# A change to a kernel

A Trainium2 kernel in Tile. Each change is traced through the code before it is run; then its result is given, and at the end why.

## The inputs

From the reference program:

~~~python
D_MODEL = 1024
BATCH = 1
SEQ = 512
DEPTH = 2
GRID_W = 64
CTX_LEN = 256
N_EVEN = (DEPTH + 1) // 2
N_ODD = DEPTH // 2
LAST_EVEN = (DEPTH - 1) - (DEPTH - 1) % 2
EPS = 1e-6
N_MOD = 9
D_FF = 2816
A_HEADS = D_MODEL // 256
A_HEAD_DIM = 64
A_V_DIM = 2 * A_HEAD_DIM
A_WIDTH = A_HEADS * A_V_DIM
Q_BLOCK = 128
ROPE_BASE = 10000.0
ROPE_FREQS = A_HEAD_DIM // 4
B_GROUPS = D_MODEL // 256
B_GROUP_CH = 128
B_WIDTH = B_GROUPS * B_GROUP_CH
B_CHUNK = 128
Q_COLS = A_HEADS * 2 * A_HEAD_DIM
K_COLS = A_HEADS * 2 * A_HEAD_DIM
V_COLS = A_HEADS * A_V_DIM
Z_COLS = 2 * B_WIDTH
IN_COLS = Q_COLS + K_COLS + V_COLS + Z_COLS
MIX_WIDTH = A_WIDTH + B_WIDTH
C_GROUPS = 4
C_GROUP_CH = D_MODEL // C_GROUPS
kernel_name = "hybrid_diffattn_gmlp_fnet_macaron_dit"
_first_inputs = setup_inputs
_narrow_inputs = setup_inputs
~~~

The reference program's inputs, by name, type and shape:

~~~text
x: float32 [1, 512, 1024]
c: float32 [1, 1024]
ctx: float32 [1, 256, 1024]
c_ctx: float32 [1024]
ada_w: float32 [2, 1024, 9216]
ada_b: float32 [2, 9216]
ffn_w_gu: float32 [2, 2, 1024, 5632]
ffn_w_down: float32 [2, 2, 2816, 1024]
mix_w_in: float32 [1, 1024, 2560]
mix_w_out: float32 [1, 1024, 1024]
diff_lambda: float32 [1, 4, 64]
diff_subln_g: float32 [1, 128]
sgu_norm_g: float32 [1, 4, 128]
sgu_norm_b: float32 [1, 4, 128]
sgu_w: float32 [1, 4, 128, 128]
sgu_b: float32 [1, 4, 128]
fourier_w_out: float32 [1, 1024, 1024]
fourier_b_out: float32 [1, 1024]
final_norm_g: float32 [1024]
~~~

## The kernel

This version passes the check below. Parts that the changes do not touch are left out, as marked.

~~~python
from contextlib import ExitStack, contextmanager
from functools import partial
import numpy as np
import concourse.bass as bass
import concourse.tile as tile
from concourse import mybir
from concourse._compat import with_exitstack
from concourse.masks import make_identity
F32 = mybir.dt.float32
F32R = mybir.dt.float32r
BF16 = mybir.dt.bfloat16
AF = mybir.ActivationFunctionType
ALU = mybir.AluOpType
AX = mybir.AxisListType
PSUM = bass.MemoryType.PSUM
P = 128
D = 1024
KD = D // P
T = 512
TC = 256
DFF = 2816
NJ = DFF // P
NMOD = 9
EPS = 1e-6
LAM_INIT = 0.2
SLOTS, TEMPS, WEIGHTS, KEPT = 56, 7, 3, 3
TAIL_FIRST, TAIL_SPLIT = 6, 4
NORM_AT, MOD_AT = 2, 3
DOWN_AT = (0, 0, 0, 0, 3, 0)
ADA0 = dict(early=4, late=4, first_down=2, down=1, ctx=1)
ADA1 = dict(begin=2, end=20, a=2.2, b=3)
FILL = (1.3, 0.5)
EXPAND_AT = (0, 1, 2, 5)
OUT_W_AT = (2, 2, 3, 4, 5, 6, 7, 7)
@with_exitstack
def kernel_body(ctx, tc, a):
    nc = tc.nc
    cpool = ctx.enter_context(tc.tile_pool(name="cpool", bufs=1))
    spool = ctx.enter_context(tc.tile_pool(name="spool", bufs=SLOTS))
    wpool = ctx.enter_context(tc.tile_pool(name="wpool", bufs=WEIGHTS))
    pairs = ctx.enter_context(tc.tile_pool(name="pairs", bufs=2, space=PSUM))
    singles = ctx.enter_context(tc.tile_pool(name="singles", bufs=4, space=PSUM))
    tpool_ = ctx.enter_context(tc.tile_pool(name="tpool_", bufs=TEMPS))
    def slot(shape, dtype, name):
        return spool.tile(shape, dtype, tag="s", name=name)
    def temp(shape, dtype, name):
        return tpool_.tile(shape, dtype, tag="t", name=name)
    ident = cpool.tile([P, P], F32, name="ident")
    make_identity(nc, ident)
    ones_d = cpool.tile([P, P], F32, name="ones_d")
    warm = cpool.tile([P, 1], F32, name="warm")
    ones_e = cpool.tile([P, P], F32, name="ones_e")
    nc.vector.memset(ones_d, 1.0 / D)
    nc.vector.memset(ones_e, 1.0 / P)
    eps_t = cpool.tile([P, 1], F32, name="eps_t")
    nc.vector.memset(eps_t, EPS)
    eps_p = cpool.tile([P, P], F32, name="eps_p")
    nc.vector.memset(eps_p, EPS)
    NV = 2 * 72 + 8 + 8 + 1
    vecs = cpool.tile([P, NV], F32, name="vecs")
    ab = [vecs[:, l * 72:(l + 1) * 72] for l in range(2)]
    fb = vecs[:, 144:152]
    fng = vecs[:, 152:160]
    subg = vecs[:, 160:161]
    modx = [cpool.tile([P, 72], F32, name=f"modx{l}") for l in range(2)]
    modc = cpool.tile([P, 40], F32, name="modc")
    lam = cpool.tile([P, 1], F32, name="lam")
    g08 = cpool.tile([P, 1], F32, name="g08")
    mfb = cpool.tile([P, 8], F32, name="mfb")
    uid = [0]
    def nm(s):
        uid[0] += 1
        return f"{s}_{uid[0]}"
    DVE, ACT, SP = mybir.EngineType.DVE, mybir.EngineType.Activation, mybir.EngineType.SP
    def mark(*engines):
        traced = nc.cur_bb.bb.instructions
        return [next(i for i in reversed(traced) if i.engine == e) for e in engines or (DVE, ACT)]
    @contextmanager
    def behind(last):
        with ExitStack() as st:
            for i in last or ():
                st.enter_context(tc.issue_after(i))
            yield
    fill_in = []
    def bank(name):
        if fill_in:
            return fill_in[0]
        return singles.tile([P, 512], F32, tag="ps", name=nm(name))
    def banks(name):
        return pairs.tile([P, 2, 512], F32, tag="pp", name=nm(name))
    def halves(n, name):
        return [t[:, q:q + 256] for t in [bank(name) for _ in range(n // 2)] for q in (0, 256)]
    def ends(q, k, nk):
        return k == 0 and q % 2 == 0, k == nk - 1 and q % 2 == 1
    def split(src, shape, mk, name):
        hi = mk(shape, F32R, nm(name + "h"))
        lo = mk(shape, F32R, nm(name + "l"))
        nc.scalar.copy(hi, src)
        nc.vector.tensor_tensor(lo, src, hi.bitcast(F32), ALU.subtract)
        return hi, lo
    def load_w(src, shape, keep=False, pin=None):
        n = int(np.prod(shape[1:]))
        if keep:
            assert n <= 512
            raw = wpool.tile([P, 512], F32, tag="rk", name=nm("rk"), bufs=KEPT)
            wl = slot([P, 512], F32R, nm("ws"))
            wh = slot([P, 512], F32R, nm("ws"))
        else:
            wl = wpool.tile([P, 1024], F32R, tag="wl", name=nm("wl"))
            wh = wpool.tile([P, 1024], F32R, tag="wh", name=nm("wh"))
            raw = wpool.tile([P, 1024], F32, tag="raw", name=nm("raw"))
        out = []
        for t in (raw, wh, wl):
            t = t[:, :n]
            if len(shape) == 3:
                t = t.rearrange("p (k c) -> p k c", k=shape[1])
            out.append(t)
        raw, wh, wl = out
        nc.sync.dma_start(raw, src)
        nc.scalar.copy(wh, raw)
        with behind(pin):
            nc.vector.tensor_tensor(wl, raw, wh.bitcast(F32), ALU.subtract)
        return wh, wl
    def mm3(ps, w, x, first, last):
        nc.tensor.matmul(ps, w[0], x[0], start=first, stop=False)
        nc.tensor.matmul(ps, w[1], x[0], start=False, stop=False)
        nc.tensor.matmul(ps, w[0], x[1], start=False, stop=last)
    def rsqrt(v, w, eps=EPS, mk=None):
        r0 = (mk or temp)([P, w], F32, nm("r0"))
        va = temp([P, w], F32, nm("va"))
        sq = temp([P, w], F32, nm("rq"))
        nc.scalar.activation(r0, v, AF.Abs_reciprocal_sqrt, bias=eps_t)
        nc.vector.tensor_scalar(va, v, eps, None, ALU.add)
        nc.scalar.activation(sq, r0, AF.Square)
        nc.vector.scalar_tensor_tensor(sq, sq, -0.5, va, ALU.mult, ALU.mult)
        nc.vector.scalar_tensor_tensor(r0, sq, 1.5, r0, ALU.add, ALU.mult)
        return r0
    class Norm:
        def __init__(self, w):
            self.w, self.acc, self.last = w, None, None
        def add(self, x, last=False):
            sq = temp([P, self.w], F32, nm("sq"))
            nc.scalar.activation(sq, x, AF.Square)
            if self.acc is None:
                self.acc = sq
                nc.scalar.activation(warm, sq[:, 0:1], AF.Abs_reciprocal_sqrt, bias=eps_t)
            elif last:
                self.last = sq
            else:
                nc.vector.tensor_tensor(self.acc, self.acc, sq, ALU.add)
        def rstd(self, mk=None):
            ps = bank("nps")[:, :self.w]
            if self.last is not None:
                nc.tensor.matmul(ps, ones_d, self.acc, start=True, stop=False)
                nc.tensor.matmul(ps, ones_d, self.last, start=False, stop=True)
            else:
                nc.tensor.matmul(ps, ones_d, self.acc, start=True, stop=True)
            self.r = rsqrt(ps, self.w, mk=mk)
    def modulated(x, r, scale1, shift, hi, lo, w):
        t = temp([P, w], F32, nm("mt"))
        nc.vector.scalar_tensor_tensor(t, x, scale1, r, ALU.mult, ALU.mult)
        nc.scalar.activation(hi, t, AF.Identity, bias=shift)
        nc.vector.scalar_tensor_tensor(lo, t, shift, hi.bitcast(F32), ALU.add, ALU.subtract)
    class Ada:
        def __init__(self, pool, loaded=True):
            self.pool = pool
            self.cb = pool.tile([P, D], F32, tag="cb", name=nm("cb"), bufs=1)
            if loaded:
                nc.sync.dma_start(self.cb, a["cb"])
                nc.scalar.activation(self.cb, self.cb, AF.Silu)
            self.ccb = None
        def ctx(self):
            self.ccb = self.pool.tile([P, D], F32, tag="ccb", name=nm("ccb"), bufs=1)
            nc.sync.dma_start(self.ccb, a["ccb"])
            nc.scalar.activation(self.ccb, self.ccb, AF.Silu)
        def load(self, l, i):
            w = self.pool.tile([P, D], F32, tag="aw", name=nm("aw"))
            nc.sync.dma_start(w, a["adaT"][l, i])
            return w
        def dot(self, w, out, c):
            junk = self.pool.tile([P, D], BF16, tag="junk", name=nm("junk"), bufs=1)
            nc.vector.scalar_tensor_tensor(junk, w, 1.0, c, ALU.mult, ALU.mult, accum_out=out)
        def one(self, l, i, with_c=False):
            w = self.load(l, i)
            self.dot(w, modx[l][:, i:i + 1], self.cb)
            if with_c:
                self.dot(w, modc[:, i:i + 1], self.ccb)
        def fin(self, dst, l, j, k=None):
            s = slice(8 * j, 8 * j + 8) if k is None else slice(8 * j + k, 8 * j + k + 1)
            one = 1.0 if j in (1, 4, 7) else 0.0
            nc.vector.scalar_tensor_tensor(dst[:, s], dst[:, s], one, ab[l][:, s], ALU.add, ALU.add)
            if j in (2, 8):
                nc.vector.tensor_scalar(dst[:, s], dst[:, s], 0.5, None, ALU.mult)
    def col(m, j, k):
        return m[:, 8 * j + k:8 * j + k + 1]
    xs = [cpool.tile([P, T], F32, name=f"x{k}") for k in range(KD)]
    def hpair(k):
        return (slot([P, T], F32R, nm(f"hh{k}")), slot([P, T], F32R, nm(f"hl{k}")))
    def hview(h, s):
        return (h[0][:, s], h[1][:, s])
    SEG = [slice(0, 256), slice(256, 512)]
    FULL = slice(0, T)
    def residual(ps, xt, gt):
        nc.vector.scalar_tensor_tensor(xt, ps, gt, xt, ALU.mult, ALU.add)
    def down(wsrc, k0, nk, outs, hook=None):
        for m in range(KD):
            w = load_w(wsrc(m, k0, nk), [P, nk, P])
            for xt, yt, gt, wd in outs:
                ps = bank("dps")[:, :wd]
                for i in range(nk):
                    mm3(ps, (w[0][:, i], w[1][:, i]), yt(k0 + i), i == 0, i == nk - 1)
                residual(ps, xt(m), gt(m))
            if hook is not None:
                hook(m)
    def tail_w(wsrc, k0, nk):
        return [load_w(wsrc(m, k0, nk), [P, nk, P], True) for m in range(KD)]
    calls = [0]
    def down_tails(ws, k0, nk, tails, first=None):
        pending = late = None
        norm_at = DOWN_AT[calls[0]]
        calls[0] += 1
        for ti, (xt, yt, gt, wd, (each, rstd, end)) in enumerate(tails):
            if first is not None and first[ti] is not None:
                first[ti](pending[0])
                pending[1](0, TAIL_FIRST)
                late = partial(pending[1], TAIL_FIRST, KD)
                pending = None
                if len(first) > len(tails):
                    first[-1]()
            if pending is not None:
                late = partial(pending[1], TAIL_SPLIT, KD)
            for m0 in (0, 4):
                if m0 and ti == len(tails) - 1:
                    for m in range(4, KD):
                        ps = (bank("dps") if m < 6 else banks("dps")[:, 0])[:, :wd]
                        for i in range(nk):
                            mm3(ps, (ws[m][0][:, i], ws[m][1][:, i]), yt(k0 + i), i == 0, i == nk - 1)
                        residual(ps, xt(m), gt(m))
                        each(m)
                    if late is not None:
                        late()
                    break
                ps = halves(4, "dps")
                for i in range(nk):
                    for q in range(4):
                        w = ws[m0 + q]
                        mm3(ps[q], (w[0][:, i], w[1][:, i]), yt(k0 + i), *ends(q, i, nk))
                    if m0 == 0 and i == norm_at and pending is not None:
                        pending[0]()
                for q in range(4):
                    residual(ps[q], xt(m0 + q), gt(m0 + q))
                for q in range(4):
                    each(m0 + q)
                if m0 == 0 and pending is not None:
                    pending[1](0, TAIL_SPLIT)
            else:
                if late is not None:
                    late()
            pending = (rstd, end)
        return pending
    def kept(src):
        ws = [load_w(src[:, b * 4:b * 4 + 4], [P, 4, P], True) for b in range(2)]
        return lambda k: (ws[k // 4][0][:, k % 4], ws[k // 4][1][:, k % 4])
    def first_w(l, i):
        return [kept(a["wgu"][2 * l + i, j, q]) for j in range(2) for q in range(2)]
    def ffn(l, i, h, gate, tails, chunks, mid=None, ctx=None, extra=None, start=None, w1=None, ahead=None, between=None):
        li = 2 * l + i
        acts, actc = {}, {}
        def evac(g, u, wd, hi, lo):
            s = temp([P, wd], F32, nm("sil"))
            nc.scalar.activation(s, g, AF.Silu)
            p = temp([P, wd], F32, nm("prod"))
            nc.vector.tensor_tensor(p, s, u, ALU.mult)
            nc.scalar.copy(hi, p)
            nc.vector.tensor_tensor(lo, p, hi.bitcast(F32), ALU.subtract)
        def act_tiles(j):
            if j not in acts:
                acts[j] = (slot([P, T], F32R, nm("ah")), slot([P, T], F32R, nm("al")))
            return acts[j]
        def gu_x(j, w, sg, hook=None):
            wd = sg.stop - sg.start
            g = bank("g")[:, :wd]
            u = bank("u")[:, :wd]
            for o, ww in ((g, w[0]), (u, w[1])):
                for k in range(KD):
                    mm3(o, ww(k), hview(h[k], sg), k == 0, k == KD - 1)
                    if hook is not None and o is u and k == NORM_AT:
                        hook()
            hi, lo = act_tiles(j)
            evac(g, u, wd, hi[:, sg], lo[:, sg])
        pins = []
        def at_mid(mid, k):
            if k == MOD_AT:
                mid[0]()
                mid[1]()
                pins.extend(mark())
        def gu_first(nj, sg, weights, before=None, after=None):
# ... lines 298 to 313 left out
        def gu_c(j, w, hook=None):
            b = bank("gc").rearrange("p (a t) -> p a t", a=2)
            for i, ww in enumerate(w):
                for k in range(KD):
                    mm3(b[:, i], ww(k), hcv(k), k == 0, k == KD - 1)
                    if hook is not None and i == 1 and k == NORM_AT:
                        hook()
            t = slot([P, 2, TC], F32R, nm("ac"))
            actc[j] = t
            evac(b[:, 0], b[:, 1], TC, t[:, 0], t[:, 1])
        def wgu(j):
            out = []
            for q in range(2):
                w = load_w(a["wgu"][li, j, q], [P, KD, P])
                out.append(lambda k, w=w: (w[0][:, k], w[1][:, k]))
            return out
        def wsrc(m, k0, nk):
            return a["wdn"][li, m][:, k0:k0 + nk]
        def hcv(k):
            return ctx["h"][k][:, 0], ctx["h"][k][:, 1]
        def yc(k):
            return actc[k][:, 0], actc[k][:, 1]
        if start is not None:
            gu_first(4, FULL, *start)
            j1 = 4
        else:
            def weights(k):
                return lambda i: w1[i](k)
            gu_first(2, SEG[0], weights, after=lambda k: at_mid(mid, k))
            gu_first(2, SEG[1], weights)
            j1 = 2
        last = len(chunks) - 1
        for ci, (c0, cn) in enumerate(chunks):
            if ci == last:
                with behind(mark(DVE, ACT, SP) if li == 0 else None):
                    ws = tail_w(wsrc, c0, cn)
            for j in range(max(j1, c0), c0 + cn):
                with behind(pins if j < 4 else None):
                    w = wgu(j)
                if j == NJ - 1:
                    if ctx is not None:
                        gu_c(j, w)
                    gu_x(j, w, SEG[0])
                    first = [None] * (len(tails) - 1) + [partial(gu_x, j, w, SEG[1])]
                    if between is not None:
                        first.append(between)
                else:
                    gu_x(j, w, FULL)
                    if ctx is not None and ci > 0:
                        gu_c(j, w)
                    first = None
                if j == NJ - 3:
                    wn = ahead()
                if extra is not None:
                    extra(j)
            if ci < last:
                outs = [(lambda m: xs[m], lambda k: acts[k], gate, T)]
                if ctx is not None and ci > 0:
                    outs.append((cx, yc, ctx["gate"], TC))
                down(wsrc, c0, cn, outs, hook=None if extra is None else lambda m: extra(ci, m))
            if ctx is not None and ci == 1:
                for b0, bn in chunks[:1]:
                    for j in range(b0, b0 + bn):
                        gu_c(j, wgu(j))
                        extra(-1)
                    down(wsrc, b0, bn, [(cx, yc, ctx["gate"], TC)])
        tl = []
        for kind, aft in tails:
            if kind == "ctx":
                tl.append((cx, yc, ctx["gate"], TC, aft))
            else:
                tl.append((lambda m, sg=kind: xs[m][:, sg], lambda k, sg=kind: hview(acts[k], sg), gate,
                           kind.stop - kind.start, aft))
        return down_tails(ws, *chunks[-1], tl, first), wn
    def next_h(l, js, segs):
        h = []
        tails = []
        for sg in segs:
            wd = sg.stop - sg.start
            n = Norm(wd)
            def each(m, n=n, sg=sg):
                n.add(xs[m][:, sg])
            def rstd(n=n):
                n.rstd()
            def end(a=0, b=KD, n=n, sg=sg, wd=wd):
                if not h:
                    h.extend(hpair(k) for k in range(KD))
                for k in range(a, b):
                    hi, lo = hview(h[k], sg)
                    modulated(xs[k][:, sg], n.r, col(modx[l], js + 1, k), col(modx[l], js, k), hi, lo, wd)
            tails.append((sg, (each, rstd, end)))
        return h, tails
    rtok = cpool.tile([P, 4, 2], F32, name="rtok")
    def fourier_h(segs):
        h = []
        tails = []
        for sg in segs:
            n = Norm(256)
            def scaled(a=0, b=KD, sg=sg):
                if not h:
                    h.extend(hpair(k) for k in range(KD))
                for k in range(a, b):
                    hi, lo = hview(h[k], sg)
                    s1 = col(modx[1], 4, k)
                    nc.scalar.activation(hi, xs[k][:, sg], AF.Copy, scale=s1)
                    nc.vector.scalar_tensor_tensor(lo, xs[k][:, sg], s1, hi.bitcast(F32), ALU.mult, ALU.subtract)
            def each(m, n=n, sg=sg, scaled=scaled):
                n.add(xs[m][:, sg])
                if sg.start:
                    scaled(m, m + 1)
            def rstd(n=n, sg=sg):
                ps = bank("nps")[:, :4]
                for i in range(2):
                    nc.tensor.matmul(ps[:, 2 * i:2 * i + 2], n.acc[:, i * P:i * P + P], ones_d[:, 0:2], start=True, stop=True)
                r = rsqrt(ps, 4)
                t0 = sg.start // P
                nc.vector.tensor_copy(rtok[:, t0:t0 + 2], r.rearrange("p (t c) -> p t c", t=2))
            def end(a=0, b=KD, sg=sg, scaled=scaled):
                if not sg.start:
                    scaled(a, b)
            tails.append((sg, (each, rstd, end)))
        return h, tails
    st0 = ExitStack()
    apool = st0.enter_context(tc.tile_pool(name="apool", bufs=2))
    crow = wpool.tile([P, D], F32, tag="raw", name="crow")[0:1]
    nc.sync.dma_start(crow, a["cb"][0:1])
    for k in range(KD):
        nc.sync.dma_start(xs[k], a["xT"][:, k])
    nc.sync.dma_start(vecs, a["vecs"])
    nc.scalar.activation(crow, crow, AF.Silu)
    ada = Ada(apool, False)
    cps = []
    for b in range(2):
        cps.append(bank("cb"))
        nc.tensor.matmul(cps[b], ones_d[0:1], crow[:, b * 512:b * 512 + 512], start=True, stop=True)
    nc.scalar.activation(warm[0:1], crow[:, 0:1], AF.Abs_reciprocal_sqrt, bias=eps_t[0:1])
    ps = bank("nps")
    sqs = []
    for k in range(KD):
        sqs.append(slot([P, T], F32, nm("sq")))
        nc.scalar.activation(sqs[k], xs[k], AF.Square)
        for o, i in ((k - 1, k),) * (k % 2) + ((k - 3, k - 1),) * (k % 4 == 3):
            nc.vector.tensor_tensor(sqs[o], sqs[o], sqs[i], ALU.add)
        if k % 4 == 3:
            nc.tensor.matmul(ps, ones_d, sqs[k - 3], start=k == 3, stop=k == 7)
    for b in range(2):
        nc.scalar.activation(ada.cb[:, b * 512:b * 512 + 512], cps[b], AF.Copy, scale=float(D))
    pins = {"sums": mark()}
    r0 = rsqrt(ps, T)
    pins["norm"] = mark()
    h = [hpair(k) for k in range(KD)]
    def start(k):
        with behind(pins["sums"] if k == 0 else pins["h"] if k == 1 else None):
            for j in (1, 0):
                ada.one(0, 8 * j + k)
                ada.fin(modx[0], 0, j, k)
        modulated(xs[k], r0, col(modx[0], 1, k), col(modx[0], 0, k), h[k][0], h[k][1], T)
        if k == 0:
            pins["h"] = mark()
    def start_w(k):
        with behind(pins["norm"] if k == 0 else pins["h"] if k < 3 else None):
            w = load_w(a["w0"][k], [P, 8, P], pin=pins["h"][:1] if k == 0 else None)
        return lambda i: (w[0][:, i], w[1][:, i])
    cxt = [slot([P, 2, TC], F32, f"cx{k}") for k in range(KD // 2)]
    def cx(m):
        return cxt[m // 2][:, m % 2]
    hc1 = []
    def ctx_h(js, norm, out, ks=range(KD)):
        for k in ks:
            t = slot([P, 2, TC], F32R, nm("hc"))
            out.append(t)
            modulated(cx(k), norm.r, col(modc, js + 1, k), col(modc, js, k), t[:, 0], t[:, 1], TC)
    def modulation(l, j, k, x=True, c=False):
        w = ada.load(l, 8 * j + k)
        for on, dst, src, layer in ((x, modx[l], ada.cb, l), (c, modc, ada.ccb, 0)):
            if on:
                ada.dot(w, dst[:, 8 * j + k:8 * j + k + 1], src)
                ada.fin(dst, layer, j, k)
    nc1 = Norm(TC)
    def ctx_load():
        with behind(mark(SP)):
            for k in range(KD // 2):
                nc.sync.dma_start(cxt[k], a["cxT"][:, 2 * k:2 * k + 2])
            ada.ctx()
    def ctx_add(k):
        for q in range(2):
            nc1.add(cx(2 * k + q))
    def modulations(js, c):
        return [((1 + c) * 1.1, partial(modulation, 0, j, k, c=c)) for j in js for k in range(KD)]
    jobs = [(0, ctx_load)] + modulations([2], True)
    jobs += [(0.7, partial(ctx_add, k)) for k in range(KD // 2)]
    jobs.append((1, nc1.rstd))
    for k in range(KD):
        jobs += [(1.1, partial(modulation, 0, j, k, False, True)) for j in (1, 0)]
        jobs.append((0.8, partial(ctx_h, 0, nc1, hc1, [k])))
    rest = modulations([3, 4], True) + modulations([5, 6, 7, 8], False)
    jobs += rest
    budget = [0]
    def some(us):
        budget[0] += us
        while jobs and budget[0] >= jobs[0][0]:
            c, f = jobs.pop(0)
            budget[0] -= c
            with behind(mark(DVE, ACT, SP) if len(jobs) < len(rest) or not rest else None):
                f()
    def extra0(j, m=None):
        if j == 7 and m is None and len(jobs) > 90:
            while jobs[0][0] > 1.5 or not jobs[0][0]:
                jobs.pop(0)[1]()
        if m is None:
            some(ADA0["ctx"] if j < 0 else ADA0["early"] if j < 8 else ADA0["late"])
        else:
            some(ADA0["first_down"] if j == 0 else ADA0["down"])
        if j == 0 and m == KD - 1:
            while len(jobs) > len(rest):
                jobs.pop(0)[1]()
            budget[0] = 0
    h2, tails = next_h(0, 3, SEG)
    hc2 = []
    nctx = Norm(TC)
    tails.insert(0, ("ctx", (lambda m: nctx.add(cx(m)), lambda: nctx.rstd(slot), lambda a=0, b=KD: None)))
    srcs = [a["wk"][0], a["wq"][0], a["wu"][0], a["wu"][1]]
    ws = []
    def mix_w(n):
        while len(ws) < n:
            ws.append(kept(srcs[len(ws)]))
    mid, _ = ffn(0, 0, h, lambda m: col(modx[0], 2, m), tails, [(0, 8), (8, 5), (13, 5), (18, 4)],
              ctx={"h": hc1, "gate": lambda m: col(modc, 2, m)}, extra=extra0, start=(start_w, start), ahead=lambda: None,
              between=lambda: mix_w(4))
    some(999)
    st0.close()
    stq = ExitStack()
    qpool = stq.enter_context(tc.tile_pool(name="qpool", bufs=4))
    st1 = ExitStack()
    gpool = st1.enter_context(tc.tile_pool(name="gpool", bufs=1))
    lt = gpool.tile([P, 2, 64], F32, name="lt")
    ls = gpool.tile([P, 2], F32, name="ls")
    lamv = gpool.tile([P, 256], F32, name="lamv")
    nc.sync.dma_start(lamv, a["lam"])
    lv = lamv.rearrange("p (a b d) -> p a b d", a=2, b=2)
    nc.vector.tensor_tensor(lt, lv[:, :, 0], lv[:, :, 1], ALU.mult)
    nc.vector.tensor_reduce(ls, lt, AX.X, ALU.add)
    nc.scalar.activation(ls, ls, AF.Exp)
    nc.vector.tensor_tensor(lam, ls[:, 1:2], ls[:, 0:1], ALU.subtract)
    nc.vector.tensor_scalar(lam, lam, -LAM_INIT, None, ALU.add)
    nc.vector.tensor_scalar(g08, subg, 1.0 - LAM_INIT, None, ALU.mult)
    def token_major(wname, outs_x, outs_c, c0, pin=None, pre=(), hook=None):
        for kp in range(KD // 2):
            if kp < len(pre):
                w = pre[kp]
            else:
                with behind(pin):
                    w = load_w(a[wname][:, 2 * kp:2 * kp + 2, c0:c0 + 512], [P, 2, 512])
            for q in range(2):
                k = 2 * kp + q
                st = [(o, (h2[k][0][:, t * P:t * P + P], h2[k][1][:, t * P:t * P + P]))
# ... lines 570 to 578 left out
    def rotated(f, later=False):
        sw = temp([P, T], F32, nm("qs"))
        for b in range(0, P, 64):
            nc.sync.dma_start(sw[b:b + 32], f[b + 32:b + 64])
            nc.sync.dma_start(sw[b + 32:b + 64], f[b:b + 32])
        nc.vector.tensor_tensor(f, f, rc, ALU.mult)
        nc.vector.tensor_tensor(sw, sw, rsn, ALU.mult)
        nc.vector.tensor_tensor(f, f, sw, ALU.add)
        if later:
            return f
        return split(f, [P, T], slot, "rot")
    def proj(w, x, width):
        ps = bank("pj")[:, :width]
        for k in range(KD):
            mm3(ps, w(k), x(k), k == 0, k == KD - 1)
        return ps
    def weights(src):
        w = load_w(src, [P, KD, P])
        return lambda k: (w[0][:, k], w[1][:, k])
    def ctx_keys(w):
        ctx_evac(proj(w, lambda k: (hc2[k][:, 0], hc2[k][:, 1]), TC))
    def ctx_evac(ps):
        if len(kc) % 2 == 0:
            kraw.append(slot([P, 2, TC], F32, nm("kraw")))
        nc.scalar.copy(kraw[-1][:, len(kc) % 2], ps)
        kc.append(None)
        if len(kc) % 2 == 0:
            kc[-1] = kc[-2] = split(kraw[-1], [P, 2, TC], slot, "kc") if len(kc) == 2 else kraw[-1]
    def key_evac(f, ps):
        nc.scalar.copy(f, ps)
    def query_evac(f, ps):
        nc.scalar.activation(f, ps, AF.Copy, scale=64 ** -0.5)
    def gelu_evac(f, ps):
        nc.scalar.activation(f, ps, AF.Gelu_apprx_tanh)
    qf, kf, kc, kraw = [], [], [], []
    mix_w(4)
    rc = gpool.tile([P, T], F32, name="rope_c")
    rsn = gpool.tile([P, T], F32, name="rope_s")
# ... lines 617 to 628 left out
        for f, ps, ev in zip(fs, o, (key_evac, query_evac, gelu_evac, gelu_evac)):
# ... lines 630 to 635 left out
    ng = gpool.tile([P, 512], F32, name="ng")
    nb = gpool.tile([P, 512], F32, name="nb")
# ... lines 638 to 643 left out
    stats = gpool.tile([P, 16, 6], F32, name="stats")
    mv = gpool.tile([P, 16, 2], F32, name="mv")
# ... lines 646 to 654 left out
        ps = proj(weights(a["wu"][g]), lambda k: h2[k], T)
# ... lines 656 to 659 left out
    for t in range(4):
        for g in range(4):
            i = 4 * t + g
            nc.vector.tensor_scalar(vgs[t][:, g * P:g * P + P], vgs[t][:, g * P:g * P + P],
                                    mv[:, i, 0:1], rs[:, i:i + 1], ALU.subtract, ALU.mult)
        nc.vector.tensor_tensor(vgs[t], vgs[t], ng, ALU.mult)
        nc.vector.tensor_tensor(vgs[t], vgs[t], nb, ALU.add)
        vg.append(split(vgs[t], [P, 512], slot, "vg"))
    yb = []
    def mixing():
        wsg = load_w(a["sgu_w"], [P, 4, P])
        for g in range(4):
# ... lines 672 to 677 left out
            y = slot([P, 4, P], F32, nm("yg"))
            nc.vector.tensor_tensor(y, ps, sgub[:, g].unsqueeze(1).to_broadcast([P, 4, P]), ALU.add)
            yv = y.rearrange("p n c -> p (n c)")
            nc.vector.tensor_tensor(yv, yv, ut[g], ALU.mult)
            yb.append(split(yv, [P, T], slot, "yb"))
    for hd in range(1, 4):
# ... lines 684 to 695 left out
    def rows(dst, b, src, m):
        queues.append(queues.pop(0))
        queues[1].dma_start(dst[64 * b:64 * b + 64].bitcast(F32), src[64 * m:64 * m + 64].bitcast(F32))
    qs, ks = [], []
    def expand(hd):
# ... lines 701 to 718 left out
        for m in range(2):
            q = qpool.tile([P, T], F32R, tag="q", name=nm("q2"))
# ... lines 721 to 725 left out
    def expansions(kp):
        if kp < 2:
            expand(kp)
# ... lines 729 to 736 left out
    tpool = st2.enter_context(tc.tile_pool(name="tpool", bufs=2))
# ... lines 738 to 743 left out
    def wo(m):
        return load_w(a["wo"][m][:, 0:4], [P, 4, P])
    def filler():
        w = wo(0)
        for m in range(KD):
            wn = wo(m + 1) if m + 1 < KD else None
            ps = bank("fl")
            for k in range(4):
                mm3(ps, (w[0][:, k], w[1][:, k]), yb[k], k == 0, k == 3)
                yield 0.65
            residual(ps, xs[m], col(modx[0], 5, m))
            for i in range(KD):
                if OUT_W_AT[i] == m:
# ... lines 757 to 762 left out
    def fill(us):
        debt[0] += us
        while debt[0] > 0:
            t = next(todo, None)
            if t is None or t < 0:
                return t is not None
            debt[0] -= t
    class Step:
        def __init__(self, hd, qt):
            self.hd, self.qt = hd, qt
        def scores(self):
            hd, cols = self.hd, slice(self.qt * P, self.qt * P + P)
            self.mx = [tpool.tile([P, 1], F32, tag=f"mx{m}", name=nm("mx")) for m in range(2)]
            self.sm = tpool.tile([P, 2], F32, tag="sm", name=nm("sm"))
            self.p = []
            sc = []
            for m in range(2):
                t = banks("sc").rearrange("p b n -> p (b n)")[:, :768]
                q = qs[hd][m][:, cols]
                kx, kctx = ks[hd][m]
                for i in range(2):
                    nc.tensor.matmul(t[:, 0:512], q, kx[i], start=i == 0, stop=i == 1)
                    nc.tensor.matmul(t[:, 512:768], q, kctx[i], start=i == 0, stop=i == 1)
                sc.append(t)
            for m in range(2):
                nc.vector.tensor_reduce(self.mx[m], sc[m], AX.X, ALU.max, negate=True)
            for m in range(2):
                p = tpool.tile([P, 768], F32, tag=f"p{m}", name=nm("p"), bufs=2)
                nc.scalar.activation(p, sc[m], AF.Exp, bias=self.mx[m],
                                     accum_out=self.sm[:, m:m + 1])
                self.p.append(p)
            sm = self.sm
            self.c = tpool.tile([P, 2], F32, tag="c", name=nm("c"))
            nc.vector.reciprocal(self.c[:, 0:1], sm[:, 1:2])
            nc.vector.scalar_tensor_tensor(self.c[:, 0:1], self.c[:, 0:1], sm[:, 0:1], lam, ALU.mult, ALU.mult)
            nc.vector.tensor_tensor(self.c[:, 1:2], sm[:, 0:1], sm[:, 0:1], ALU.mult)
            if self.qt == 0:
                e2.append(temp([P, 4, P], F32, nm("e2")))
            self.e2 = e2[-1]
            nc.scalar.activation(self.e2[:, self.qt], eps_p, AF.Copy, scale=self.c[:, 1:2])
        def difference(self):
            p = self.p
            nc.vector.scalar_tensor_tensor(p[0], p[1], self.c[:, 0:1], p[0], ALU.mult, ALU.add)
        def transposed(self, at, b, nk):
            tp = tps[b // 4]
            c = self.qt % 2 * P
            for kk in range(nk):
                nc.tensor.transpose(tp[:, kk], self.p[0][:, (b + kk) * P:(b + kk + 1) * P], ident)
            for i in range(0, nk, 2):
                if b == 0:
                    nc.scalar.copy(at[(b + i) // 2][:, :, c:c + P], tp[:, i:i + 2])
                else:
                    nc.vector.tensor_copy(at[(b + i) // 2][:, :, c:c + P], tp[:, i:i + 2])
    def head_norm(o, hd):
        sq = temp([P, T], F32, nm("osq"))
        nc.scalar.activation(sq, o, AF.Square)
        n = tps[1].rearrange("p k c -> p (k c)")
        nc.tensor.matmul(n, ones_e, sq, start=True, stop=False)
        for qt in range(4):
            nc.tensor.matmul(n[:, qt * P:qt * P + P], e2[hd][:, qt], ident, start=False, stop=qt == 3)
        r = temp([P, T], F32, nm("hr"))
        nc.scalar.activation(r, n, AF.Ln)
        nc.scalar.activation(r, r, AF.Exp, scale=-0.5)
        y = temp([P, T], F32, nm("ya"))
        va = temp([P, T], F32, nm("hv"))
        nc.scalar.activation(va, n, AF.Copy, scale=-0.5)
        nc.scalar.activation(sq, r, AF.Square)
        nc.vector.tensor_tensor(va, va, sq, ALU.mult)
        nc.vector.scalar_tensor_tensor(y, o, g08, r, ALU.mult, ALU.mult)
        nc.vector.scalar_tensor_tensor(y, va, 1.5, y, ALU.add, ALU.mult)
        ya.append(split(y, [P, T], slot, "ya"))
    steps = [Step(hd, qt) for hd in range(4) for qt in range(4)]
    tc.keep_in_program_order(nc.scalar.preload_act_table_set("natural_log_exp_and_others"))
    at = None
    def values(hd, half):
        es = slice(hd * P, hd * P + P)
        oh = o[:, half * 256:half * 256 + 256]
        for kk in range(6):
            nc.tensor.matmul(oh, vt[kk][:, es], at[kk // 2][:, kk % 2], start=kk == 0, stop=kk == 5)
        if half == 1:
            head_norm(o, hd)
    for s in range(len(steps) + 2):
        if s < len(steps):
            steps[s].scores()
            for hd in range(2, 4):
                if s == EXPAND_AT[hd]:
                    expand(hd)
        if 0 < s <= len(steps):
            steps[s - 1].difference()
        if s % 2 == 1 and s > 2:
            values((s - 3) // 4, (s - 3) % 4 // 2)
            fill(FILL[1])
        else:
            fill(FILL[0])
        if 0 < s <= len(steps):
            prev = steps[s - 1]
            if s % 2 == 1:
                at = [slot([P, 2, 256], F32, nm("at")) for _ in range(3)]
            prev.transposed(at, 0, 4)
            prev.transposed(at, 4, 2)
    while fill(1000):
        pass
    fill_in.clear()
    st2.close()
    stq.close()
    st3 = ExitStack()
    apool = st3.enter_context(tc.tile_pool(name="apool1", bufs=2))
    ymix = yb + ya
    h3, tails = next_h(0, 6, SEG)
    def out_src(wname):
        return lambda m, k0, nk: a[wname][m][:, k0:k0 + nk]
    def out_tails(ws, ys, gate, tails):
        tl = [(lambda m, sg=sg: xs[m][:, sg], lambda k, sg=sg: hview(ys[k], sg), gate, sg.stop - sg.start, aft)
              for sg, aft in tails]
        return down_tails(ws, 4, 4, tl)
    w1 = first_w(0, 1)
    mid = out_tails(wtail, ymix, lambda m: col(modx[0], 5, m), tails)
    chunks = [(0, 6), (6, 6), (12, 6), (18, 4)]
    jobs.extend((1.1, partial(modulation, 1, j, k)) for j in range(NMOD) for k in range(KD))
    budget[0] = 0
    h4, tails = next_h(1, 0, SEG)
    rest = []
    def extra1(j, m=None):
        nonlocal ada
        if j == ADA1["begin"] and m is None:
            with behind(mark()):
                ada = Ada(apool)
        elif m is None and ADA1["begin"] < j < ADA1["end"]:
            some(ADA1["a"])
    def extra2(j, m=None):
        if m is None and j < ADA1["end"]:
            some(ADA1["b"])
    mid, w1 = ffn(0, 1, h3, lambda m: col(modx[0], 8, m), tails, chunks, mid=mid, w1=w1,
                  ahead=lambda: first_w(1, 0), extra=extra1)
    def dft_tables():
        return load_w(a["dft_c"], [P, 512], True), [load_w(a["dft_t"][:, t], [P, 512], True) for t in range(4)]
    h5, tails = fourier_h(SEG)
    mid, (tc_, tt) = ffn(1, 0, h4, lambda m: col(modx[1], 2, m), tails, chunks, mid=mid, w1=w1, ahead=dft_tables, extra=extra2)
    some(999)
    st3.close()
    st4 = ExitStack()
    fpool = st4.enter_context(tc.tile_pool(name="fpool", bufs=1))
    dc = fpool.tile([P, KD], F32, name="dc")
    ds = fpool.tile([P, 4], F32, name="ds")
    dcs = fpool.tile([P, 4, 2], F32, name="dcs")
    dch, dcl = (fpool.tile([P, KD], F32R, name=n) for n in ("dch", "dcl"))
    dsh, dsl = (fpool.tile([P, 4], F32R, name=n) for n in ("dsh", "dsl"))
    alt = fpool.tile([P, 2], F32R, name="alt")
    def constant():
        nc.vector.memset(alt.bitcast(F32), 0.0)
        nc.vector.memset(dcs, 0.0)
        nc.vector.tensor_scalar(dc, modx[1][:, 24:32], float(T) ** 0.5, None, ALU.mult)
        nc.vector.tensor_tensor(ds, dc[:, 0::2], dc[:, 1::2], ALU.add)
        for src, hi, lo in ((dc, dch, dcl), (ds, dsh, dsl)):
            nc.vector.tensor_copy(hi, src)
            nc.vector.tensor_tensor(lo, src, hi.bitcast(F32), ALU.subtract)
        nc.vector.tensor_copy(alt[:, 0:1], tc_[0][:, 128:129].bitcast(F32))
        ps = bank("dc")[:, :4]
        for kt in range(2):
            cs = slice(256 * kt, 256 * kt + P)
            mm3(ps, (tc_[0][:, cs], tc_[1][:, cs]), (dch[:, kt::2], dcl[:, kt::2]), kt == 0, kt == 1)
        nc.vector.tensor_copy(dcs[:, :, 0], ps)
    gh = [[None] * 4 for _ in range(4)]
    ny = fpool.tile([P, 4, 2, 4], F32R, name="ny")
    for t0, g in [(t0, g) for t0 in (0, 2) for g in range(4)]:
        if 2 * t0 + g in (4, 5):
            ps = banks("G")[:, :, :256]
        else:
            ps = bank("G").rearrange("p (t c) -> p t c", t=2)
        for t in range(2):
            ts_ = slice((t0 + t) * P, (t0 + t) * P + P)
            for kt in range(2):
                hk = h5[2 * g + kt]
                cs = slice(256 * kt, 256 * kt + 256)
                nc.tensor.matmul(ps[:, t], hk[0][:, ts_], tc_[0][:, cs], start=kt == 0, stop=False)
                nc.tensor.matmul(ps[:, t], hk[0][:, ts_], tc_[1][:, cs], start=False, stop=False)
                nc.tensor.matmul(ps[:, t], hk[1][:, ts_], tc_[0][:, cs], start=False, stop=kt == 1)
        pair = [slot([P, 2, 256], F32R, nm("gt")) for _ in range(2)]
        for t in range(2):
            rt = rtok[:, t0 + t, 0:1]
            nc.scalar.activation(pair[0][:, t], ps[:, t], AF.Copy, scale=rt)
            nc.vector.scalar_tensor_tensor(pair[1][:, t], ps[:, t], rt, pair[0][:, t].bitcast(F32),
                                           ALU.mult, ALU.subtract)
            gh[t0 + t][g] = (pair[0][:, t], pair[1][:, t])
        for q in range(2):
            nc.vector.tensor_copy(ny[:, t0:t0 + 2, q, g], pair[q][:, :, 128].bitcast(F32))
        if t0 == 0 and g == 0:
            constant()
            mid[0]()
            mid[1]()
    COS, SIN = slice(0, 258), slice(256, 512)
    pn = bank("pn")[0:4, :258]
    for t in range(4):
        mm3(pn, (ny[:, t, 0], ny[:, t, 1]), (tt[t][0][:, COS], tt[t][1][:, COS]), t == 0, t == 3)
        if t == 0:
            for d in (dsh, dsl):
                nc.tensor.matmul(pn[:, 0:2], d, alt, start=False, stop=False)
    fn = fpool.tile([4, 512], F32, name="fn")
    nc.vector.tensor_copy(fn[:, 0:257], pn[:, 0:257])
    nc.vector.tensor_copy(fn[:, 511:256:-1], pn[:, 1:256])
    fnh = fpool.tile([4, 512], F32R, name="fnh")
    fnl = fpool.tile([4, 512], F32R, name="fnl")
    nc.scalar.copy(fnh, fn)
    nc.vector.tensor_tensor(fnl, fn, fnh.bitcast(F32), ALU.subtract)
    for k in range(KD):
        nc.vector.tensor_tensor(mfb[:, k:k + 1], col(modx[1], 5, k), fb[:, k:k + 1], ALU.mult)
    yf = []
    for g in range(4):
# ... lines 971 to 978 left out
        nc.vector.memset(ob[0:1], 0.0)
        for tl, (f, r) in enumerate(((ALU.subtract, ALU.add), (ALU.add, ALU.subtract))):
            y = slot([P, T], F32, nm("yf"))
            nc.vector.tensor_tensor(y[:, 0:257:256], e[:, 0:257:256], dcs[:, g], ALU.add)
            nc.vector.tensor_tensor(y[:, 1:256], e[:, 1:256], ob[:, 1:256], f)
            nc.vector.tensor_tensor(y[:, 511:256:-1], e[:, 1:256], ob[:, 1:256], r)
# ... lines 985 to 991 left out
    down(lambda m, k0, nk: a["wf"][m][:, k0:k0 + nk], 0, 4,
         [(lambda m: xs[m], lambda k: yf[k], lambda m: col(modx[1], 5, m), T)],
         hook=lambda m: nc.scalar.activation(xs[m], xs[m], AF.Identity, bias=mfb[:, m:m + 1]))
    w1 = first_w(1, 1)
    mid = out_tails(ws, yf, lambda m: col(modx[1], 5, m), tails)
    tails = []
    for sg in SEG:
        n = Norm(256)
        def each(m, n=n, sg=sg):
            n.add(xs[m][:, sg], m == KD - 1 and sg.stop == T)
        def end(a0=0, b0=KD, n=n, sg=sg):
            ot = []
# ... lines 1004 to 1008 left out
            for i, t in enumerate(ot):
                for q in range(2):
                    nc.vector.tensor_tensor(t[:, q], t[:, q], n.r, ALU.mult)
                k = a0 + 2 * i
                if i == 0 and a0 == 0 and sg.stop == T:
# ... lines 1014 to 1017 left out
        tails.append((sg, (each, n.rstd, end)))
    last = ffn(1, 1, h6, lambda m: col(modx[1], 8, m), tails, chunks, mid=mid, w1=w1, ahead=lambda: None)[0]
    last[0]()
    last[1]()
# ... lines 1022 to 1049 left out
    def rows(w):
        return w.reshape(-1, P, w.shape[-1]).transpose(1, 0, 2)
    def tiles(w):
        k, m = w.shape
        return w.reshape(k // P, P, m // P, P).transpose(2, 1, 0, 3)
    def wide(v):
        return np.broadcast_to(v.reshape(1, -1), (P, v.size))
# ... lines 1057 to 1072 left out
    def halves(w):
        return w.reshape(D, 8, 2, 2, 16).transpose(0, 1, 3, 2, 4).reshape(D, 512)
# ... lines 1075 to 1091 left out
def kernel(**inputs):
# ... lines 1093 to 1099 left out
    for name, v in arrays.items():
        aps[name] = nc.dram_tensor(f"in_{name}", v.shape, mybir.dt.from_np(v.dtype), kind="ExternalInput").ap()
    aps["out"] = nc.dram_tensor("out_dram", (P, KD, T), F32, kind="ExternalOutput").ap()
# ... lines 1103 to 1108 left out
~~~

## The check

Each version is built for the chip and then run in the instruction-level simulator with its race detector on. The run must end, and the outputs must be finite and agree with the reference within bounds. A version can fail by a data race, a semaphore race, a deadlock, NaN or inf, wrong values, a read of memory that it has not written, or a refusal by the build. The simulator fills memory that was never written with NaN and refuses most reads of bytes that still belong to an earlier tile. Tile gives a tile its slot at its first write; tiles of one tag take their slots in the order in which the code first writes them, while other ready work may be reordered; a deadlock over slots is found when the kernel is built. The race detector takes semaphore waits and drains, with what follows from them, as order. Queue order serves between TensorE's matmuls and transposes, except in the row-tile case below; on another engine it does not order a compute instruction's write after an earlier compute instruction's read, whatever the distance. It also counts as data races, when nothing orders them, two engines on one PSUM bank and 32-partition quadrant, reads included; two matmuls from different row tiles of one tiling mode into one bank and quadrant; and two Pool instructions in which different Q7 cores both read or both write the same 16 partitions, the cores being counted from each operand's start partition. A wait on an engine's compute instruction covers its earlier compute instructions. Most reads of SBUF or PSUM bytes last written under another tensor's name are refused, padding included.

## Change 1, to the kernel above

~~~diff
--- before.py
+++ after.py
@@ -169,6 +169,7 @@
                 nc.sync.dma_start(self.cb, a["cb"])
                 nc.scalar.activation(self.cb, self.cb, AF.Silu)
             self.ccb = None
+            self.junk = slot([P, D], BF16, nm("junk"))
         def ctx(self):
             self.ccb = self.pool.tile([P, D], F32, tag="ccb", name=nm("ccb"), bufs=1)
             nc.sync.dma_start(self.ccb, a["ccb"])
@@ -178,8 +179,7 @@
             nc.sync.dma_start(w, a["adaT"][l, i])
             return w
         def dot(self, w, out, c):
-            junk = self.pool.tile([P, D], BF16, tag="junk", name=nm("junk"), bufs=1)
-            nc.vector.scalar_tensor_tensor(junk, w, 1.0, c, ALU.mult, ALU.mult, accum_out=out)
+            nc.vector.scalar_tensor_tensor(self.junk, w, 1.0, c, ALU.mult, ALU.mult, accum_out=out)
         def one(self, l, i, with_c=False):
             w = self.load(l, i)
             self.dot(w, modx[l][:, i:i + 1], self.cb)
@@ -434,7 +434,7 @@
             tails.append((sg, (each, rstd, end)))
         return h, tails
     st0 = ExitStack()
-    apool = st0.enter_context(tc.tile_pool(name="apool", bufs=2))
+    apool = st0.enter_context(tc.tile_pool(name="apool", bufs=3))
     crow = wpool.tile([P, D], F32, tag="raw", name="crow")[0:1]
     nc.sync.dma_start(crow, a["cb"][0:1])
     for k in range(KD):
@@ -462,11 +462,15 @@
     r0 = rsqrt(ps, T)
     pins["norm"] = mark()
     h = [hpair(k) for k in range(KD)]
+    ab1 = apool.tile([P, 2, KD], F32, name="ab1", bufs=1)
+    nc.vector.tensor_copy(ab1[:, 0], ab[0][:, 0:8])
+    nc.vector.tensor_scalar(ab1[:, 1], ab[0][:, 8:16], 1.0, None, ALU.add)
     def start(k):
         with behind(pins["sums"] if k == 0 else pins["h"] if k == 1 else None):
             for j in (1, 0):
                 ada.one(0, 8 * j + k)
-                ada.fin(modx[0], 0, j, k)
+            both = modx[0][:, k:k + 9:8]
+            nc.vector.tensor_tensor(both, both, ab1[:, :, k], ALU.add)
         modulated(xs[k], r0, col(modx[0], 1, k), col(modx[0], 0, k), h[k][0], h[k][1], T)
         if k == 0:
             pins["h"] = mark()
@@ -866,7 +870,7 @@
     st2.close()
     stq.close()
     st3 = ExitStack()
-    apool = st3.enter_context(tc.tile_pool(name="apool1", bufs=2))
+    apool = st3.enter_context(tc.tile_pool(name="apool1", bufs=3))
     ymix = yb + ya
     h3, tails = next_h(0, 6, SEG)
     def out_src(wname):
~~~

### Trace

1. Hunks in order.
- `Ada.__init__`: adds `self.junk = slot([P, D], BF16, ...)`, from `spool` tag "s" (56 slots).
- `dot`: drops the `apool` tag "junk" (bufs=1); every dot writes `self.junk`.
- First `apool`: bufs 2 to 3, so tag "aw" has three 4096-byte buffers.
- `ab1`: new [P, 2, 8] F32 in `apool`, written by two DVE instructions. `start` replaces two `fin` calls by one add over columns k and k+8 of `modx[0]`.
- `apool1`: bufs 2 to 3.

2. Is `ab1` right? `ab1[:, 0]` copies bias columns 0..7 (j=0), and `ab1[:, 1]` is columns 8..15 plus 1.0 (j=1). `k:k + 9:8` gives columns k and k+8: 0 and 8 for k=0, 3 and 11 for k=3, 7 and 15 for k=7. `fin` added 0.0 for j=0 and 1.0 for j=1, so the values match up to rounding order. `vecs` is loaded by DMA earlier, and both halves of `ab1` are written before `start`. `accum_out` from the two `ada.one` calls writes both columns before the add. All operands are F32 in SBUF with shape [P, 2]; this part closes.

3. Does the junk fit its slot? 1024 bf16 are 2048 bytes, equal to [P, 512] F32. The output is never read, and successive writes are DVE writes to one tracked tile. The removed tag carried only the same write-after-write order, so no data consumer loses a wait.

4. Does SBUF hold the third `aw`? In bytes per partition:
- `spool` 56*2048 = 114688.
- `wpool` 3*3*4096 + 3*2048 = 43008.
- `tpool_` 7*2048 = 14336.
- `cpool`, small tiles rounded to 32 bytes: four [P, P] 2048, `vecs` 672, `modx` 576, `modc` 160, `mfb` and `rtok` 64, four single columns 128, `xs` 16384; sum 20032.

The base is 192064. `apool` is now `cb` 4096 + `ccb` 4096 + `aw` 12288 + `ab1` 64 = 20544. The total is 212608. The Trainium skill's SBUF page puts the usable space near 208 KiB, leaving a few hundred bytes. It fits by that figure, though narrowly. The later `apool1` has `cb` 4096 + `aw` 12288 = 16384, less than the former 18432 of the first phase.

5. How long does the new slot stay taken? It is held from the first dot of an `Ada` to its last. In the first phase that may run to `some(999)` after `ffn(0, 0)`. Its last chunk (18, 4), just before `gu_c(21)` finishes, holds: `ws` 16, `h` 16, `hc1` 8, `cxt` 4, `acts` 18..20 6, `actc` 18..21 4. That is 54, or 55 with junk. `gu_c(21)` is the last reader of `hc1`, so 8 slots return before `acts[21]` needs 2. No block there.

6. The tails of `ffn(0, 0)`: `actc` goes after the context tail, `h` after `gu_x(21, SEG[1])`. Then `ws` 16, `cxt` 4, `acts` 8, `nctx` r0 1 and 12 of `h2` make 41, 42 with junk. `mix_w(4)` asks for 16 more: 58, where it was 57 before. The last kept weights wait, but the final tail's matmuls read only `ws` and `acts`, already written, and each m returns two `ws` slots. That wait resolves.

7. The second `Ada` is made at j == 2 of `ffn(0, 1)`. `extra1` calls `some(2.2)` for j = 3..19, 17 times, and each job costs 1.1: two per call, 34 jobs. There are 9*8 = 72, so 38 remain for `extra2` in `ffn(1, 0)`. The one `self.junk` is written at j=3 and again by those 38, so its slot is occupied throughout the end of `ffn(0, 1)`.

8. What else holds slots there? Chunks are (0,6), (6,6), (12,6), (18,4). The first `w1` is done after j=1, and `acts` 12..17 return after the third `down`. In first-write order for the last chunk:
- `h3`: 8 pairs, 16.
- `ws = tail_w(...)`: 8 kept loads of two slots, 16; sum 32.
- `acts` 18 and 19: 4; sum 36.
- at j == 19 `wn = ahead()` is `first_w(1, 0)`: 4 kept sources, each two loads of two slots, 16; sum 52.
- `acts[20]`: 2; sum 54.
- `acts[21]`: 2; sum 56.

Without junk this fills `SLOTS` = 56 exactly. With junk it is 57, so the lo tile of `acts[21]` has no free slot.

9. Can any of the 56 be returned first?
- `ws`: last read in the second tail, after the first tail, each group ending with i = 3, which is `acts[21]`.
- `acts` 18..20: read by the same tails.
- next `w1`: read in `ffn(1, 0)` against `h4`, produced by the tails' `end`.
- junk: the remaining dots are traced in `ffn(1, 0)`. `rest = []` makes `some` use `behind(mark(DVE, ACT, SP))`, so they are tied behind that later work and cannot be hoisted.
- `h3`: last read by `gu_x(21, SEG[1])`. Its matmuls do not read `acts[21]`, so this exit needs a check.

10. The `h3` exit turns on PSUM. `first` is `[None, gu_x SEG[1]]`, hence the call comes after the whole ti=0 tail. That tail runs m0=0 with `halves(4)`, two `singles` banks, and m0=4 with two more: all 4 of tag "ps". Each group issues i = 0, 1, 2, then waits for lo of `acts[21]` in `mm3(..., w[0], x[1])`. No residual can finish and no bank returns. `g` of SEG[1] is the fifth bank in first-write order and cannot be placed. `fill_in` is cleared, and `banks` is not used in ti=0, so `pairs` gives no way round.

11. The cycle: `acts[21]` lo waits for a slot; the only exit, `h3`, waits for SEG[1] matmuls; they wait for a bank; the banks wait for tail matmuls that read `acts[21]` lo. This does not depend on timing.

12. The remaining place: `ffn(1, 0)` has `dft_tables` as `ahead`, 5 kept loads, 10 slots: 16+16+8+10+1 = 51, so no shortage there.

13. Forecast: the scale-shift rewrite holds, and the space sum is close but within the limit; a refusal for space is the secondary possibility. The fault expected first is a slot deadlock, found when the kernel is built, at the last weight block of `ffn(0, 1)`.

Verdict before the run: it deadlocks (chance of passing: 6 in 100).

### Result

The version deadlocked.

~~~text
DeadlockException: Deadlock detected!
Tile raw_1898_11292 (needed by I-11293, InstDMACopy from kernel.py::119) is waiting for a slot of tag 'raw' of pool 'wpool' (bufs=3); all of that tag's slots are held by raw_1881_11208, raw_1884_11214, raw_1895_11286.
Tile al_1790_10553 (needed by I-10559, InstTensorTensor from kernel.py::275) is waiting for a slot of tag 's' of pool 'spool' (bufs=56); all of that tag's slots are held by ah_1725_10278, ah_1739_10356, ah_1777_10482, ah_1789_10552, al_1726_10279, al_1740_10357, al_1778_10483, hh0_1313_7910, hh1_1315_7912, hh2_1317_7914, hh3_1319_7916, hh4_1321_7918, hh5_1323_7920, hh6_1325_7922, hh7_1327_7924, hl0_1314_7911, hl1_1316_7913, hl2_1318_7915, hl3_1320_7917, hl4_1322_7919, hl5_1324_7921, hl6_1326_7923, hl7_1328_7925, junk_1386_8365, ws_1694_10169, ws_1695_10170, ws_1697_10175, ws_1698_10176, ws_170 [cut]
Tile rk_2214_13128 (needed by I-13131, InstDMACopy from kernel.py::119) is waiting for a slot of tag 'rk' of pool 'wpool' (bufs=3); all of that tag's slots are held by rk_2205_13110, rk_2208_13116, rk_2211_13122.
Tile g_1805_10692 (needed by I-10694, InstMatmult from kernel.py::125) is waiting for a slot of tag 'ps' of pool 'singles' (bufs=4); all of that tag's slots are held by dps_1793_10560, dps_1794_10561, dps_1799_10626, dps_1800_10627.
If the tiles on a line above must be live at the same time, raise bufs= for their tag or give some of them another tag.
  line 1107, in kernel: with _tile.TileContext(nc) as tc:
~~~

## Trying a fix

Steps 7 to 11 found this: junk_1386 occupies the 56th slot, al_1790 is the lo tile of `acts[21]`, dps_1793, 1794, 1799 and 1800 hold the banks, and g_1805 cannot free `h3`. The holder list is cut. The second `Ada` needs its junk outside tag "s".

~~~diff
--- before.py
+++ after.py
@@ -170,5 +170,8 @@
                 nc.scalar.activation(self.cb, self.cb, AF.Silu)
             self.ccb = None
-            self.junk = slot([P, D], BF16, nm("junk"))
+            if loaded:
+                self.junk = pool.tile([P, D], BF16, tag="junk", name=nm("junk"), bufs=1)
+            else:
+                self.junk = slot([P, D], BF16, nm("junk"))
         def ctx(self):
             self.ccb = self.pool.tile([P, D], F32, tag="ccb", name=nm("ccb"), bufs=1)
~~~

Only the second `Ada` has `loaded` true, so `ffn(0, 1)` returns to exactly 56 slots and `acts[21]` can be written. `apool1` becomes 16384 + 2048 = 18432 bytes, below the 20544 of the first `apool`, where the slot remains necessary. Three `aw` buffers remain in both phases. The main risk is the first phase's space total of 212608 against about 212992; the slot order there already got past the build's scheduling. Chance of passing: 86 in 100.

The patched version passed the check.

The pass bears out that the second `Ada`'s junk held the slot that the lo tile of `acts[21]`, the 57th in first-write order, was waiting for, and that the layout fits. The patch cures the fault, adds no order, and keeps three `aw` buffers in both phases. It gives up junk outside `self.pool` in the second phase. "where the slot remains necessary" holds only with the other pools' sizes kept. The patched version was not run on a chip, and no printed line needs the same mend.

## Why change 1 failed

A tile keeps its slot until its last accessor, and a slot is given at the first write. The check's description gives the second rule, and the holders in the message agree with the first. Before the change, the junk's own tag in `self.pool` with `bufs=1` kept it out of tag "s", so the end of `ffn(0, 1)` could use all of `SLOTS`.

On a chip. The build stops while the instructions are being ordered, so no program exists and nothing reaches a chip.

The trace in hindsight. The forecast of a slot deadlock was right. Steps 8 to 11 decided it, and they hold. Of the 56 holders, 28 are printed whole: 16 of `h3`, 7 of `acts`, the junk and 4 named `ws`. The list is cut in the next `ws` name; the remaining 28 fit the rest of the 32 slots that step 8 counts for `tail_w` and `first_w(1, 0)`. Step 12 counts one slot too many: the 38 remaining jobs are used up by the calls of `some(3)` for j = 2 to 15, so the junk is not needed in the last chunk of `ffn(1, 0)`. The sum there is 50, and the step's conclusion stands. The space doubt of step 4 closes as well: the patched version leaves the first phase as the change made it, at 212608 bytes by that count, and the build accepted it.

To carry over. When a change moves a long-lived scratch tile into a shared slot tag, recount that tag at its fullest point in first-write order. Then check whether the tiles that could leave depend on work that itself waits for the missing slot, either directly or, as here, through something that such work holds, such as a PSUM bank.
